# A change to a kernel

A Trainium2 kernel in raw Bass. Each change is traced through the code before it is run; then its result is given, and at the end why.

## The inputs

From the reference program:

~~~python
D_MODEL = 1024
BATCH = 1
SEQ = 256
DEPTH = 2
D_MIX = D_MODEL
HEAD_DIM = 64
A_HEADS = 6
A_DIM = A_HEADS * HEAD_DIM
IDX_HEADS = 4
IDX_DIM = 64
TOPK_MAX = 256
Q_BLOCK = 128
B_HEADS = 6
B_DK = 64
B_DV = 64
B_DIM = B_HEADS * B_DV
HGRN_CHUNK = 64
C_GROUPS = 4
C_DIM = D_MIX - A_DIM - B_DIM
C_GROUP_DIM = C_DIM // C_GROUPS
C_CHUNK = 128
ROPE_THETA = 10000.0
F_DENSE = 2816
N_EXPERTS = 8
TOP_K = 2
F_EXPERT = 3584
N_DENSE = (DEPTH + 1) // 2
N_MOE = DEPTH // 2
EPS = 1e-6
IN_WIDTHS = (A_DIM, HEAD_DIM, HEAD_DIM, IDX_HEADS * IDX_DIM, IDX_DIM, IDX_HEADS, B_HEADS * B_DK, B_HEADS * B_DK, B_HEADS * B_DV, B_HEADS * B_DV, 2 * C_DIM)
IN_DIM = sum(IN_WIDTHS)
NSA_HEADS = 6
NSA_KV_GROUPS = 2
NSA_REP = NSA_HEADS // NSA_KV_GROUPS
N_BRANCH = 3
CMP_LEN = 32
CMP_STRIDE = 16
CMP_HIDDEN = 2 * HEAD_DIM
SEL_BLOCK = 64
SEL_TOP_N = 16
WINDOW = 512
NSA_Q_BLOCK = 32
MLA_HEADS = 5
MLA_Q_RANK = 256
MLA_KV_RANK = 128
MLA_NOPE_DIM = 64
MLA_ROPE_DIM = 32
MLA_V_DIM = 64
def setup_inputs(seed=0):
    out = dict(first_inputs(seed))
    for name, value in second_inputs(seed + 1).items():
        if name != "x":
            out[name + "_2"] = value
    return out
def setup_inputs(seed=0):
    import zlib
    import numpy as np
    out = dict(_drawn_inputs(seed))
    spreads = {}
    factors = {'hgrn_out_norm': 5.238,
     'gmlp_vnorm_g': 7.005,
     'gmlp_vnorm_b': 5.12,
     'gmlp_b_s': 7.888,
     'ln1_gain_2': 2.981,
     'cmp_pos_k_2': 8.0,
     'cmp_pos_v_2': 11.847,
     'mla_q_norm_2': 8.0,
     'mla_kv_norm_2': 8.0,
     'ret_gn_gain_2': 6.437,
     'ln2_gain_2': 4.414}
    for name, (base, spread) in spreads.items():
        noise = np.random.default_rng([zlib.crc32(name.encode()), seed]).standard_normal(out[name].shape)
        drawn = base * np.exp(spread * noise) if base else spread * noise
        out[name] = __import__('jax').numpy.asarray(drawn.astype(out[name].dtype))
    for name, factor in factors.items():
        out[name] = (out[name] * factor).astype(out[name].dtype)
    return out
~~~

## The kernel

This version passes the check below. Parts that the changes do not touch are left out, as marked.

~~~python
from contextlib import ExitStack
import numpy as np
import concourse.bass as bass
from concourse import mybir
F32 = mybir.dt.float32
I32 = mybir.dt.int32
ALU = mybir.AluOpType
ACT = mybir.ActivationFunctionType
AX = mybir.AxisListType.X
P = 128
S = 256
D = 1024
KD = D // P
DEPTH = 2
HD = 64
# ... lines 16 to 19 left out
F_DENSE, F_EXPERT, D_FF, NE = 2816, 3584, 4096, 8
SLOTS, SLOT = 7, 4096
# ... lines 22 to 54 left out
    def rates(theta, dim, heads, at, width=P):
# ... lines 56 to 89 left out
    for tile, name, rows in ((0, "c", 8), (0, "g_norm_mix", 16), (0, "g_norm_ffn", 16), (0, "g_final", 8),
                             (0, "ln1_gain_2", 16), (0, "ln2_gain_2", 16), (0, "final_gain_2", 8),
                             (0, "mla_q_norm_2", 4), (0, "mla_kv_norm_2", 2), (0, "hgrn_lb_logits", 6),
                             (1, "b_ada", 96), (2, "cmp_pos_k_2", 32), (2, "cmp_pos_v_2", 32)):
# ... lines 94 to 96 left out
    for name, rows in (("onorm", 2), ("ret_gain", 6)):
# ... lines 98 to 114 left out
def ffn_groups(width):
    return [(f, min(512, width - f)) for f in range(0, width, 512)]
# ... lines 117 to 122 stand in the diff
    for layer in range(DEPTH):
        out = before
# ... lines 125 to 146 left out
    for layer in range(DEPTH):
        after += [("in2", layer, i) for i in range(3)] + [("cmp", layer)] + [("in2", layer, i) for i in range(3, 5)]
        after += [("mla", layer), ("in2", layer, 5), ("in2", layer, 6), ("decay", layer)] + [("out2", layer, h) for h in range(2)]
        n = D_FF // 512
        for kind in ("sup", "sdown"):
# ... lines 152 to 163 stand in the diff
        self.known, self.names, self.last = known, {}, {}
# ... lines 165 to 176 left out
def program(nc, given, out, known, stop=None, dumps=None):
    count = Counts(known)
    up, at, now = count.up, count.at, count.now
    with ExitStack() as ctx:
        def sb(name, shape, dt=F32):
            return ctx.enter_context(nc.sbuf_tensor(name, shape, dt))
        def sem(name):
            return ctx.enter_context(nc.semaphore(name))
        ring = sb("ring", [P, SLOTS, SLOT])
# ... lines 186 to 189 left out
        hT = sb("hT", [P, KD, S])
        mixT = sb("mixT", [P, KD, S])
# ... lines 192 to 201 left out
        acc = ctx.enter_context(nc.psum_tensor("acc", [P, 4, 512], F32))
        wrk = ctx.enter_context(nc.psum_tensor("wrk", [P, 4, 512], F32))
# ... lines 204 to 222 left out
        landed = [sem(f"landed{i}") for i in range(SLOTS)]
        freed_by_pe = sem("freed_by_pe")
        freed_by_dve = sem("freed_by_dve")
        pe_done, act_done = sem("pe_done"), sem("act_done")
        dve_done, pool_done = sem("dve_done"), sem("pool_done")
        ffn_silu = sem("ffn_silu")
        ffn_act = sem("ffn_act")
        ffn_read = sem("ffn_read")
        picked = sem("picked")
        pick_turned = sem("pick_turned")
        pick_ready = sem("pick_ready")
        gathered = sem("gathered")
        tokens_ready = sem("tokens_ready")
        rows_ready = sem("rows_ready")
        scattered = sem("scattered")
# ... lines 238 to 244 stand in the diff
        weights_summed, tokens_summed, acts_summed = sem("weights_summed"), sem("tokens_summed"), sem("acts_summed")
        produced, first_kept, combined = sem("produced"), sem("first_kept"), sem("combined")
        z_ready, squared, fallen = sem("z_ready"), sem("squared"), sem("fallen")
        first_picked = sem("first_picked")
        quarters_picked = sem("quarters_picked")
        last_rows, last_weights, last_share = sem("last_rows"), sem("last_weights"), sem("last_share")
        out_landed = sem("out_landed")
        free, counts = {}, {"pe": 0, "dve": 0}
        UP_TILES = F_EXPERT // P
        FREED = len(EXPERTS)
# ... lines 255 to 262 left out
        for n, item in enumerate(BEFORE):
            note(n, item)
        before_experts = dict(counts)
        for i, item in enumerate(EXPERTS):
# ... lines 267 to 272 left out
        for i, item in enumerate(AFTER):
# ... lines 274 to 276 left out
        def freeing(item):
            assert free[PLACE[item]][0] is freed_by_pe
            return free[PLACE[item]][1]
        def slot_of(item):
            return ring[:, PLACE[item] % SLOTS, :]
        def w_cols(item, width):
            return slot_of(item)[:, 0:KD * width].rearrange("p (k f) -> p k f", k=KD)
        def by_rows(w):
            return w.rearrange("(k p) f -> p k f", p=P)
# ... lines 286 to 354 left out
        total = [0] * SLOTS
        for n, item in enumerate(BEFORE):
# ... lines 357 to 364 stand in the diff
            land[n] = total[n % SLOTS]
        def landing(item):
            n = PLACE[item]
# ... lines 368 to 388 left out
        m_order = sb("m_order", [1, NE], I32)
        ORDERED = 18
        block = ctx.enter_context(nc.Block())
        stops = {}
        def body_sync(sp):
# ... lines 394 to 396 left out
            for n, item in enumerate(BEFORE):
                if stop is not None and n >= stop[0]:
                    break
                if n == 4:
# ... lines 401 to 403 left out
                    sp.dma_start(const[:, REST], g["consts"][:, REST]).then_inc(rest_landed, 16)
                if n >= SLOTS:
                    sp.wait_ge(*free_of(n - SLOTS))
# ... lines 407 to 441 stand in the diff
                    for place, src in loads(item):
                        sp.dma_start(place, src).then_inc(landed[n % SLOTS], 16)
        accv = acc[:, :, :].rearrange("p b (h t) -> p (b h) t", t=S)
        T0, T1 = slice(0, P), slice(P, S)
        ident, ones, headsum = K("ident"), K("ones"), K("headsum")
# ... lines 447 to 683 left out
        def norm_act(act, tag, x_ready, scale_of, shift_of, place=None, wait_scale=(), between=lambda: None):
# ... lines 685 to 923 left out
        Z = lambda o, *shape: carve(SCR, o, *shape)
# ... lines 925 to 1041 left out
            dve.tensor_copy(b["place"], head_sum(b)).then_inc(dve_done, up("dve", "head out", tag, head))
# ... lines 1043 to 1497 left out
        DOWN_GROUPS = ffn_groups(F_DENSE)
# ... lines 1499 to 1857 left out
        m_rows = Z(5120, 2, D)
        m_pick, m_wpick, m_wpickT = Z(7168, 2, S), Z(7680, 2, S), Z(8192, 2, S)
# ... lines 1860 to 1863 left out
        m_part = Z(9072, 2, 4)
# ... lines 1865 to 1873 stand in the diff
        in_routes = Z(9124, 6, NE + 1)
        in_gate, in_pos = in_routes[:, 0:2, :], in_routes[:, 2:4, :]
        m_count, m_true, o_rank, o_over = Z(9178, NE), Z(9186, NE), Z(9194, NE), Z(9202, NE - 1)
        o_more, o_same, o_here = (Z(9210 + 64 * i, NE, NE) for i in range(3))
# ... lines 1878 to 1884 stand in the diff
        flat_wrk = wrk[:, :, :].rearrange("p b n -> p (b n)")
        def first_tile(g):
            return EXPERT_GROUPS[g][0] // P
        def tiles_of(g):
            return EXPERT_GROUPS[g][1] // P
# ... lines 1890 to 1895 left out
        def expert_rows(item):
            return slot_of(item).rearrange("p (j d) -> p j d", d=D)
        def item_ks(item):
            n = SLOT // EXPERT_GROUPS[item[1]][1]
# ... lines 1900 to 1905 stand in the diff
            return slice(2 * P * (j // 2) + j % 2, 2 * P * (j // 2) + 2 * P, 2)
        y_sum = mixT
        MOE = tile_base("moe", 0)
        flat_mix = mixT[:, :, :].rearrange("p k t -> p (k t)")
        flat_acc = acc[:, :, :].rearrange("p b n -> p (b n)")
# ... lines 1911 to 1954 left out
                dve.tensor_tensor(m_cmp[2 + t], m_cmp[2 + t], K("before").rearrange("p (a b) -> p a b", a=NE), ALU.mult)\
# ... lines 1956 to 2000 left out
        def order_dve(dve):
# ... lines 2002 to 2007 left out
            dve.tensor_tensor(o_same, o_same, K("before").rearrange("p (a b) -> p a b", a=NE), ALU.mult).then_inc(ordered, 1)
# ... lines 2009 to 2031 left out
            dve.wait_ge(ordered, 16)
# ... lines 2033 to 2055 stand in the diff
                    for kind, lo in (("egate", 0), ("eup", S)):
                        for item in expert_items(kind, g):
                            w = expert_cols(item)
                            for k, at_ in item_ks(item):
                                mm = pe.matmul(wrk[:, j % 4, lo:lo + width], w[:, at_, tile_columns(g, j)], hT[:, k, 0:width],
                                               start=(k == 0), stop=(k == KD - 1))
                        if kind == "eup":
                            mm.then_inc(general_up, 1)
                        elif j == tiles_of(g) - 1:
# ... lines 2065 to 2071 stand in the diff
                if g == n_groups - 1:
                    for b in range(blocks):
                        for t in range(2):
# ... lines 2075 to 2081 stand in the diff
                            for j in range(4):
                                mm = pe.matmul(acc[:, 2 * b + n, :], E_ACT[g % 2][:, 4 * item[2] + j, b * P:(b + 1) * P],
# ... lines 2084 to 2091 stand in the diff
                        mm = pe.matmul(wrkv[:, k, 0:width], m_h[:, t, k * P:(k + 1) * P], m_pick[:, t, 0:width],
# ... lines 2093 to 2103 stand in the diff
                    for b in range(blocks):
                        mm = pe.matmul(accv[:, k, :], m_rows[:, b, k * P:(k + 1) * P], m_wpickT[:, b, :],
# ... lines 2106 to 2113 stand in the diff
                mm = pe.matmul(accv[:, k, :], m_rows[:, 0, k * P:(k + 1) * P], m_wpickT[:, 0, :], start=True, stop=True)
                if k % 2:
# ... lines 2116 to 2138 stand in the diff
            def pick(e):
                for t in range(2):
# ... lines 2141 to 2149 stand in the diff
                    dve.wait_ge(ffn_silu, e * UP_TILES + (MOE + i + 1))
                    dve.tensor_tensor(E_ACT[g % 2][:, j, 0:width], F_SIL[:, i % 4, 0:width], wrk[:, i % 4, S:S + width], ALU.mult)\
                       .then_inc(ffn_act, 1)
                dve.wait_ge(pick_turned, e + 1)
                pick(e + 1)
                dve.wait_ge(scattered, e + 1)
                dve.tensor_tensor(y_sum[:, :, :], accv, y_sum[:, :, :], ALU.add).then_inc(share_added, 1)
            order_dve(dve)
            dve.memset(mixT[:, :, :], 0.0).then_inc(share_added, 1)
# ... lines 2159 to 2166 stand in the diff
        moved = acc[:, 2:4, :].rearrange("p b (k t) -> p (b k) t", t=P)
        moved_out = acc[:, 2:4, :].rearrange("p b (h t) -> p (b h) t", t=S)
# ... lines 2169 to 2175 stand in the diff
            return light(e) or middle(e)
# ... lines 2177 to 2179 left out
            return slice(half * LIGHT, half * LIGHT + LIGHT)
# ... lines 2181 to 2199 stand in the diff
                    mm = pe.matmul(moved[:, k, 0:room(e)], m_h[:, t, k * P:(k + 1) * P], m_pick[:, t, 0:room(e)],
                                   start=(t == 0), stop=(t == 1))
# ... lines 2202 to 2215 stand in the diff
            def rise(e, g):
                for kind, lo in (("egate", GATE_AT), ("eup", UP_AT)):
                    banks_read(e, g, kind)
                    for item in expert_items(kind, g):
                        arrive(e, item)
                        w = expert_cols(item)
                        for k, at_ in item_ks(item):
# ... lines 2223 to 2228 stand in the diff
                for kind, lo in (("egate", GATE_AT), ("eup", UP_AT)):
                    banks_read(e, g, kind)
                    for item in expert_items(kind, g):
# ... lines 2232 to 2251 left out
                        else:
                            quarters()
# ... lines 2254 to 2264 stand in the diff
                mm.then_inc(light_turned, 1)
            def fall(e, g):
                pe.wait_ge(light_ready, thin_slice(e, g) + 1)
                for item in expert_items("edown", g):
                    arrive(e, item)
                    w = expert_rows(item)
                    for h in range(2):
                        for j in range(4):
                            at_ = (4 * item[2] + j) * P
                            mm = pe.matmul(acc[:, h, :], H_TURNED[:, g % 2, at_:at_ + P], w[:, j, h * 512:(h + 1) * 512],
                                           start=(g == 0 and item[2] == 0 and j == 0), stop=(g == E_LAST and j == 3), skip_group_check=True)
                    mm.then_inc(freed_by_pe, 1)
            def fall_light(e, g):
# ... lines 2278 to 2280 left out
                for item in expert_items("edown", g):
# ... lines 2282 to 2304 left out
                    else:
# ... lines 2306 to 2311 stand in the diff
            def scatter_half(e, half):
                if thin(e):
                    for i in range(2):
                        for d in range(2):
                            rows, at_ = rows_at(e, d), (2 * half + i) * P
# ... lines 2317 to 2326 left out
                else:
                    for i in range(4):
                        at_ = (4 * half + i) * P
                        mm = pe.matmul(moved_out[:, i, :], m_rows[:, 0, at_:at_ + P], m_wpickT[:, 0, :], start=True, stop=True)
# ... lines 2331 to 2339 stand in the diff
                    scatter_half(e - 1, 0)
                turn_light(e, 0)
                up_(e, 1)
                if e:
                    pe.wait_ge(share_added, 2 * e - 1)
                    scatter_half(e - 1, 1)
# ... lines 2346 to 2370 stand in the diff
                for d in range(2):
                    mm = pe.matmul(accv[:, 4 * d + i, :], m_rows[rows_at(NE - 1, d), 0, i * P:i * P + P],
# ... lines 2373 to 2375 left out
        def experts_few_act(act):
# ... lines 2377 to 2383 stand in the diff
                blocks = 2 if middle(e) else 1
# ... lines 2385 to 2399 stand in the diff
                        weights(e)
            tokens(0)
            for e in range(NE):
# ... lines 2403 to 2411 stand in the diff
                for t in range(2):
                    dve.tensor_scalar(m_pick[:, t, 0:room(e)], K("slot_ids")[:, 0:room(e)], pos_[:, t, e:e + 1], None, ALU.is_equal)\
                       .then_inc(picked, 1)
# ... lines 2415 to 2425 left out
            def share(e, half):
# ... lines 2427 to 2434 left out
                else:
                    dve.wait_ge(share_added, 2 * e - 2)
                    dve.tensor_tensor(y, more, y, ALU.add).then_inc(share_added, 1)
# ... lines 2438 to 2444 stand in the diff
                    dve.wait_ge(gathered, e + 1)
# ... lines 2446 to 2463 stand in the diff
                general(eng)
            with eng.Else():
# ... lines 2466 to 2644 left out
        STEPS_FIRST = ("p nq0", "p nks", "p nvw0", "r nq0", "p nvw1", "r nks", "p nq1")
        BESIDE = (("p nkw", "r nq1"), ("p nvs0", "r nkw", "p nvs1"), ("p nkc",), ("p nq2", "r nkc"), ("p nvc", "r nq2"),
# ... lines 2647 to 2651 left out
        STEPS = STEPS_FIRST + tuple(step for steps in BESIDE for step in steps)
# ... lines 2653 to 3296 left out
    _, count = written(None, arrays, _bacc)
    nc, _ = written(count.names, arrays, _bacc)
    r = _run(nc, [{f"in_{name}_dram": a for name, a in arrays.items()}], core_ids=[0])
    return r.results[0]["out_0_dram"]
~~~

## The check

Each version is built for the chip and then run in the instruction-level simulator with its race detector on. The run must end, and the outputs must be finite and agree with the reference within bounds. A version can fail by a data race, a semaphore race, a deadlock, NaN or inf, wrong values, a read of memory that it has not written, or a refusal by the build. The simulator fills memory that was never written with NaN and refuses most reads of bytes that still belong to an earlier tile.

## Change 1, to the kernel above

~~~diff
--- before.py
+++ after.py
@@ -117,6 +117,20 @@
 EXPERT_GROUPS = [(0, F_EXPERT % 1024)] + [(f, 1024) for f in range(F_EXPERT % 1024, F_EXPERT, 1024)]
 def expert_items(kind, g):
     return [(kind, g, b) for b in range(EXPERT_GROUPS[g][1] // 512)]
+WIDE_GROUPS = [(0, 2048), (2048, F_EXPERT - 2048)]
+def wide_items(kind, g):
+    return [(kind, g, b) for b in range(KD * WIDE_GROUPS[g][1] // SLOT if kind != "wdown" else WIDE_GROUPS[g][1] // 512)]
+def wide_pieces(item):
+    kind, g, b = item
+    w = WIDE_GROUPS[g][1]
+    pieces, o = [], SLOT * b
+    while o < SLOT * (b + 1):
+        k, c = divmod(o, w)
+        rows = max(1, (SLOT * (b + 1) - o) // w) if c == 0 else 1
+        n = min(w - c, SLOT * (b + 1) - o) if rows == 1 else w
+        pieces.append((o - SLOT * b, k, rows, c, n))
+        o += rows * n
+    return pieces
 def stream_items():
     before = [("ada", 0, i) for i in range(4)]
     experts, after = [], []
@@ -152,12 +166,17 @@
             for i in range(n):
                 after += [(kind, layer, i), (kind + "room", layer, i)]
     assert len(experts) % SLOTS == 0
-    return before, experts, after
-BEFORE, EXPERTS, AFTER = stream_items()
+    odd = []
+    for g in range(len(WIDE_GROUPS)):
+        odd += wide_items("wgate", g) + wide_items("wup", g) + wide_items("wdown", g)
+    assert len(odd) == len(experts)
+    return before, experts, odd, after
+BEFORE, EXPERTS, ODD_EXPERTS, AFTER = stream_items()
 FIRST_EXPERT = len(BEFORE)
 FIRST_AFTER = FIRST_EXPERT + NE * len(EXPERTS)
 PLACE = {item: n for n, item in enumerate(BEFORE)}
 PLACE.update({item: FIRST_EXPERT + n for n, item in enumerate(EXPERTS)})
+PLACE.update({item: FIRST_EXPERT + n for n, item in enumerate(ODD_EXPERTS)})
 PLACE.update({item: FIRST_AFTER + n for n, item in enumerate(AFTER)})
 class Counts:
     def __init__(self, known):
@@ -238,7 +257,7 @@
         share_added = sem("share_added")
         ordered = sem("ordered")
         light_turned, light_ready = sem("light_turned"), sem("light_ready")
-        general_up = sem("general_up")
+        general_up, wide_gated = sem("general_up"), sem("wide_gated")
         d_first_sums, d_weight_sums, d_token_sums = sem("d_first_sums"), sem("d_weight_sums"), sem("d_token_sums")
         d_produced, d_first_kept = sem("d_produced"), sem("d_first_kept")
         d_combined = sem("d_combined")
@@ -357,8 +376,17 @@
             total[n % SLOTS] += 16 * len(loads(item))
             land[n] = total[n % SLOTS]
         at_experts = list(total)
+        def expert_landed(item):
+            own = ODD_EXPERTS if item[0][0] == "w" else EXPERTS
+            mine = [other for other in own if PLACE[other] % SLOTS == PLACE[item] % SLOTS]
+            upto = [16 * expert_dmas(other) for other in mine]
+            return sum(upto[:mine.index(item) + 1]), sum(upto)
+        def expert_dmas(item):
+            return len(wide_pieces(item)) if item[0] in ("wgate", "wup") else 1
+        EVEN_LANDS = [16 * (len(EXPERTS) // SLOTS)] * SLOTS
+        ODD_LANDS = [sum(16 * expert_dmas(item) for item in ODD_EXPERTS if PLACE[item] % SLOTS == i) for i in range(SLOTS)]
         for i in range(SLOTS):
-            total[i] += 16 * NE * (len(EXPERTS) // SLOTS)
+            total[i] += NE // 2 * (EVEN_LANDS[i] + ODD_LANDS[i])
         for i, item in enumerate(AFTER):
             n = FIRST_AFTER + i
             total[n % SLOTS] += 16 * len(loads(item))
@@ -407,35 +435,43 @@
                 for place, src in loads(item):
                     sp.dma_start(place, src).then_inc(landed[n % SLOTS], 16)
             if stop is None:
-                sources = {"egate": g["moe_w_gate"], "eup": g["moe_w_up"], "edown": g["moe_w_down"]}
+                sources = {"egate": g["moe_w_gate"], "eup": g["moe_w_up"], "edown": g["moe_w_down"],
+                           "wgate": g["moe_w_gate"], "wup": g["moe_w_up"], "wdown": g["moe_w_down"]}
                 def expert_load(item, n, which):
                     kind, g_, b = item
-                    f, w = EXPERT_GROUPS[g_]
+                    f, w = (WIDE_GROUPS if kind[0] == "w" else EXPERT_GROUPS)[g_]
                     src = sources[kind][0][which]
-                    if kind == "edown":
+                    if kind in ("edown", "wdown"):
                         f += 512 * b
-                        rows = 2 if w == 1024 else 1
+                        rows = 2 if w > 512 else 1
                         sp.dma_start(ring[:, n % SLOTS, :].rearrange("p (b x) -> p b x", b=4 // rows),
                                      src[f:f + 512].rearrange("(b p j) d -> p b (j d)", p=P, j=rows)).then_inc(landed[n % SLOTS], 16)
+                    elif kind in ("wgate", "wup"):
+                        for o, k, rows, c, m in wide_pieces(item):
+                            sp.dma_start(ring[:, n % SLOTS, o:o + rows * m].rearrange("p (k f) -> p k f", k=rows),
+                                         by_rows(src)[:, k:k + rows, f + c:f + c + m]).then_inc(landed[n % SLOTS], 16)
                     else:
                         ks = SLOT // w
                         sp.dma_start(ring[:, n % SLOTS, :].rearrange("p (k f) -> p k f", k=ks),
                                      by_rows(src)[:, ks * b:ks * b + ks, f:f + w]).then_inc(landed[n % SLOTS], 16)
+                def expert_wait(i, e, odd):
+                    s, v, d = free[FIRST_EXPERT + i - SLOTS + (0 if i >= SLOTS else len(EXPERTS))]
+                    back = 0 if i >= SLOTS else d
+                    sp.wait_ge(s, e * (2 * d) + (v + odd * d - back))
                 for i, item in enumerate(EXPERTS):
                     sp.wait_ge(*free_of(FIRST_EXPERT + i - SLOTS))
                     expert_load(item, FIRST_EXPERT + i, 0)
                 sp.wait_ge(ordered, ORDERED)
-                with sp.Fori(1, NE) as e:
-                    which = sp.value_load(m_order[0:1, bass.ds(e, 1)], min_val=0, max_val=NE - 1)
-                    for i, item in enumerate(EXPERTS):
-                        n = FIRST_EXPERT + i
-                        if i >= SLOTS:
-                            s, v, d = free[n - SLOTS]
-                            sp.wait_ge(s, e * d + v)
-                        else:
-                            s, v, d = free[n - SLOTS + len(EXPERTS)]
-                            sp.wait_ge(s, e * d + (v - d))
-                        expert_load(item, n, which)
+                which = sp.value_load(m_order[0:1, 1:2], min_val=0, max_val=NE - 1)
+                for i, item in enumerate(ODD_EXPERTS):
+                    expert_wait(i, 0, 1)
+                    expert_load(item, FIRST_EXPERT + i, which)
+                with sp.Fori(1, NE // 2) as e:
+                    for odd, items in ((0, EXPERTS), (1, ODD_EXPERTS)):
+                        which = sp.value_load(m_order[0:1, bass.ds(e * 2 + odd, 1)], min_val=0, max_val=NE - 1)
+                        for i, item in enumerate(items):
+                            expert_wait(i, e, odd)
+                            expert_load(item, FIRST_EXPERT + i, which)
                 for i, item in enumerate(AFTER):
                     n = FIRST_AFTER + i
                     sp.wait_ge(*free_of(n - SLOTS))
@@ -1865,9 +1901,10 @@
         m_many = sb("m_many", [1, NE], I32)
         m_any = sb("m_any", [1, 1], I32)
         LIGHT = HD
-        HEAVY = NE // 2 - 1
+        WIDE = NE // 2 - 2
+        LAST_LIGHT = 6
         HEAVY_AT = 4
-        OVER = (P + 0.4) / HEAVY
+        OVER = (P + 0.4) / WIDE
         MIDDLE = LIGHT + HD // 2
         THIRTY = HD // 2
         all_routes = Z(9088, 4, NE + 1)
@@ -1878,7 +1915,7 @@
         o_part = Z(9402, 6, NE * NE).rearrange("p i (q e) -> p i q e", q=NE)
         o_wide = Z(11834, NE)
         M_SIL, M_ACT, M_TURNED = Z(0, 768), Z(768, 768), Z(1536, 2, 768)
-        L_SIL, L_ACT, L_TURNED = Z(9786, 512), Z(10298, 512), Z(10810, 2, 512)
+        L_SIL, L_ACT, L_TURNED = Z(11842, D), Z(6144, D), Z(9786, 2, D)
         H_SIL, H_ACT, H_TURNED = Z(2048, D), Z(11842, D), Z(0, 2, D)
         E_ACT = [Z(0, 8, S), Z(9786, 8, S)]
         GATE_AT, UP_AT = 0, 1024
@@ -1900,6 +1937,8 @@
             return [(n * item[2] + i, i) for i in range(n)]
         def last_item(kind, g):
             return expert_items(kind, g)[-1]
+        def last_of(odd, part, g):
+            return (wide_items("w" + part, range(len(WIDE_GROUPS))[g]) if odd else expert_items("e" + part, range(len(EXPERT_GROUPS))[g]))[-1]
         def tile_columns(g, j):
             if tiles_of(g) == 4:
                 return slice(j * P, (j + 1) * P)
@@ -2033,23 +2072,36 @@
             dve.tensor_copy(m_order[:, :], in_routes[0:1, 4, 0:NE]).then_inc(ordered, 1)
             dve.tensor_scalar(m_many[:, :], in_routes[0:1, 5, 0:NE], P + 0.5, None, ALU.is_gt).then_inc(ordered, 1)
             dve.wait_ge(ordered, ORDERED)
-        def by_count(eng, e, body):
-            many = eng.value_load(m_many[0:1, bass.ds(e, 1)], min_val=0, max_val=1)
+        def by_count(eng, pair, odd, body):
+            many = eng.value_load(m_many[0:1, bass.ds(pair * 2 + odd, 1)], min_val=0, max_val=1)
             with eng.If(many == 0):
-                body(e, 1)
+                body(pair, odd, 1)
             with eng.Else():
-                body(e, 2)
+                body(pair, odd, 2)
+        def wide_first(g):
+            return WIDE_GROUPS[g][0] // P
+        def wide_tiles(g):
+            return WIDE_GROUPS[g][1] // P
+        def wide_act(j):
+            return E_ACT[j // 8][:, j % 8, :]
+        def wide_columns(kind, g, k, c, n, step=1):
+            w = WIDE_GROUPS[g][1]
+            b, at_ = divmod(k * w + c, SLOT)
+            assert at_ + (n - 1) * step < SLOT
+            return slot_of((kind, g, b))[:, at_:at_ + (n - 1) * step + 1:step]
+        def wide_tile(kind, g, k, j):
+            return wide_columns(kind, g, k, 2 * P * (j // 2) + j % 2, P, 2)
         def experts_any_pe(pe):
             n_groups = len(EXPERT_GROUPS)
             base = MOE
-            def arrive(e, item):
-                n = PLACE[item]
-                mine = (n - FIRST_EXPERT) // SLOTS + 1
-                pe.wait_ge(landed[n % SLOTS], e * (16 * (len(EXPERTS) // SLOTS)) + (at_experts[n % SLOTS] + 16 * mine))
-            def rise(e, g, width):
+            def arrive(pair, odd, item):
+                n = PLACE[item] % SLOTS
+                here, _ = expert_landed(item)
+                pe.wait_ge(landed[n], pair * (EVEN_LANDS[n] + ODD_LANDS[n]) + (at_experts[n] + odd * EVEN_LANDS[n] + here))
+            def rise(pair, e, g, width):
                 for kind in ("egate", "eup"):
                     for item in expert_items(kind, g):
-                        arrive(e, item)
+                        arrive(pair, 0, item)
                 for j in range(tiles_of(g)):
                     i = first_tile(g) + j
                     pe.wait_ge(ffn_act, e * UP_TILES + (base + i - 3))
@@ -2065,7 +2117,45 @@
                             mm.then_inc(freed_by_pe, len(expert_items(kind, g)))
                 pe.wait_ge(ffn_act, e * UP_TILES + (base + first_tile(g) + tiles_of(g)))
                 pe.transpose(wrk[:, 0, 0:P], ident, ident).then_inc(freed_by_pe, len(expert_items("eup", g)))
-            def fall(e, g, blocks):
+            def wide_rise(pair, e, g, width):
+                first, tiles = wide_first(g), wide_tiles(g)
+                if g == 0:
+                    pe.wait_ge(ffn_act, e * UP_TILES + base)
+                for kind, lo in (("wgate", 0), ("wup", S)):
+                    for item in wide_items(kind, g):
+                        arrive(pair, 1, item)
+                    if kind == "wup":
+                        pe.wait_ge(ffn_silu, e * UP_TILES + (base + first + tiles))
+                    for j in range(tiles):
+                        if j >= 4:
+                            pe.wait_ge(ffn_silu if kind == "wgate" else ffn_act, e * UP_TILES + (base + first + j - 3))
+                        for k in range(KD):
+                            mm = pe.matmul(wrk[:, j % 4, lo:lo + width], wide_tile(kind, g, k, j), hT[:, k, 0:width],
+                                           start=(k == 0), stop=(k == KD - 1))
+                        mm.then_inc(wide_gated if kind == "wgate" else general_up, 1)
+                    if kind == "wup":
+                        pe.wait_ge(ffn_act, e * UP_TILES + (base + first + tiles))
+                    pe.transpose(wrk[:, 0, S:S + P], ident, ident)\
+                      .then_inc(freed_by_pe, len(wide_items(kind, g)))
+            def wide_fall(pair, e, g, blocks):
+                if g == 0:
+                    pe.wait_ge(share_added, e + 1)
+                if g == len(WIDE_GROUPS) - 1:
+                    for b in range(blocks):
+                        for t in range(2):
+                            mm = pe.transpose(wrk[:, 3, b * S + t * P:b * S + (t + 1) * P], m_wpick[:, t, b * P:(b + 1) * P], ident)
+                    mm.then_inc(pick_turned, 1)
+                for item in wide_items("wdown", g):
+                    arrive(pair, 1, item)
+                    w = expert_rows(item)
+                    for b in range(blocks):
+                        for n in range(2):
+                            for j in range(4):
+                                mm = pe.matmul(acc[:, 2 * b + n, :], wide_act(4 * item[2] + j)[:, b * P:(b + 1) * P],
+                                               w[:, j, n * 512:(n + 1) * 512], start=(g == 0 and item[2] == 0 and j == 0),
+                                               stop=(g == len(WIDE_GROUPS) - 1 and j == 3), skip_group_check=True)
+                    mm.then_inc(freed_by_pe, 1)
+            def fall(pair, e, g, blocks):
                 pe.wait_ge(ffn_act, e * UP_TILES + (base + first_tile(g) + tiles_of(g)))
                 if g == 0:
                     pe.wait_ge(share_added, e + 1)
@@ -2075,7 +2165,7 @@
                             mm = pe.transpose(wrk[:, 3, b * S + t * P:b * S + (t + 1) * P], m_wpick[:, t, b * P:(b + 1) * P], ident)
                     mm.then_inc(pick_turned, 1)
                 for item in expert_items("edown", g):
-                    arrive(e, item)
+                    arrive(pair, 0, item)
                     w = expert_rows(item)
                     for b in range(blocks):
                         for n in range(2):
@@ -2084,8 +2174,9 @@
                                                w[:, j, n * 512:(n + 1) * 512], start=(g == 0 and item[2] == 0 and j == 0),
                                                stop=(g == n_groups - 1 and j == 3), skip_group_check=True)
                     mm.then_inc(freed_by_pe, 1)
-            def expert(e, blocks):
+            def expert(pair, odd, blocks):
                 width = blocks * P
+                e = pair * 2 + odd
                 pe.wait_ge(picked, e * 4 + 4)
                 for k in range(KD):
                     for t in range(2):
@@ -2093,11 +2184,16 @@
                                        start=(t == 0), stop=(t == 1))
                 mm.then_inc(gathered, 1)
                 pe.wait_ge(tokens_ready, e + 1)
-                for g in range(n_groups + 1):
-                    if g < n_groups:
-                        rise(e, g, width)
-                    if g >= 1:
-                        fall(e, g - 1, blocks)
+                if odd:
+                    for g in range(len(WIDE_GROUPS)):
+                        wide_rise(pair, e, g, width)
+                        wide_fall(pair, e, g, blocks)
+                else:
+                    for g in range(n_groups + 1):
+                        if g < n_groups:
+                            rise(pair, e, g, width)
+                        if g >= 1:
+                            fall(pair, e, g - 1, blocks)
                 pe.wait_ge(pick_ready, e + 1)
                 pe.wait_ge(rows_ready, e + 1)
                 for k in range(KD):
@@ -2106,8 +2202,9 @@
                                        start=(b == 0), stop=(b == blocks - 1))
                 mm.then_inc(scattered, 1)
             pe.wait_ge(ordered, ORDERED)
-            with pe.Fori(0, NE) as e:
-                by_count(pe, e, expert)
+            with pe.Fori(0, NE // 2) as pair:
+                for odd in range(2):
+                    by_count(pe, pair, odd, expert)
             pe.wait_ge(last_rows, 1)
             pe.wait_ge(last_weights, 1)
             for k in JOINT_ORDER:
@@ -2116,23 +2213,29 @@
                     mm.then_inc(last_share, 1)
         def experts_any_act(act):
             n = len(EXPERT_GROUPS)
-            def expert(e, blocks):
+            def expert(pair, odd, blocks):
                 width = blocks * P
+                e = pair * 2 + odd
                 act.wait_ge(gathered, e + 2)
                 act.activation(hT[:, :, 0:width], wrkv[:, :, 0:width], ACT.Copy).then_inc(tokens_ready, 1)
-                for i in range(UP_TILES):
+                for g in range(len(WIDE_GROUPS) if odd else 0):
+                    for j in range(wide_tiles(g)):
+                        act.wait_ge(wide_gated, pair * UP_TILES + (wide_first(g) + j + 1))
+                        act.activation(wide_act(j)[:, 0:width], wrk[:, j % 4, 0:width], ACT.Silu).then_inc(ffn_silu, 1)
+                for i in range(0 if odd else UP_TILES):
                     act.wait_ge(general_up, e * UP_TILES + (i + 1))
                     act.wait_ge(ffn_act, e * UP_TILES + (MOE + i - 3))
                     act.activation(F_SIL[:, i % 4, 0:width], wrk[:, i % 4, 0:width], ACT.Silu).then_inc(ffn_silu, 1)
                 act.wait_ge(pick_turned, e + 1)
                 act.activation(m_wpickT[:, 0:blocks, :].rearrange("p b t -> p (b t)"), wrk[:, 3, 0:blocks * S], ACT.Copy)\
                    .then_inc(pick_ready, 1)
-                act.wait_ge(freed_by_pe, e * FREED + freeing(last_item("edown", n - 1)))
+                act.wait_ge(freed_by_pe, e * FREED + freeing(last_of(odd, "down", -1)))
                 act.activation(m_rows[:, 0:blocks, :].rearrange("p b d -> p (b d)"), flat_acc[:, 0:blocks * D], ACT.Copy)\
                    .then_inc(rows_ready, 1)
             act.wait_ge(ordered, ORDERED)
-            with act.Fori(0, NE) as e:
-                by_count(act, e, expert)
+            with act.Fori(0, NE // 2) as pair:
+                for odd in range(2):
+                    by_count(act, pair, odd, expert)
             act.wait_ge(share_added, NE + 1)
             act.activation(m_rows[:, 0, 0:1], m_rows[:, 0, 0:1], ACT.Copy).then_inc(last_rows, 1)
         def experts_any_dve(dve):
@@ -2141,9 +2244,15 @@
                     pos_, gate_ = (v[:, t, bass.ds(e, 1)] for v in (in_pos, in_gate))
                     dve.tensor_scalar(m_pick[:, t, :], K("slot_ids"), pos_, None, ALU.is_equal).then_inc(picked, 1)
                     dve.tensor_scalar(m_wpick[:, t, :], K("slot_ids"), pos_, gate_, ALU.is_equal, ALU.mult).then_inc(picked, 1)
-            def expert(e, blocks):
+            def expert(pair, odd, blocks):
                 width = blocks * P
-                for i in range(UP_TILES):
+                e = pair * 2 + odd
+                for g in range(len(WIDE_GROUPS) if odd else 0):
+                    for j in range(wide_tiles(g)):
+                        dve.wait_ge(general_up, e * UP_TILES + (wide_first(g) + j + 1))
+                        dve.wait_ge(ffn_silu, e * UP_TILES + (MOE + wide_first(g) + j + 1))
+                        dve.tensor_tensor(wide_act(j)[:, 0:width], wide_act(j)[:, 0:width], wrk[:, j % 4, S:S + width], ALU.mult).then_inc(ffn_act, 1)
+                for i in range(0 if odd else UP_TILES):
                     g, j = tile_at(i)
                     if j == 0 and g >= 2:
                         dve.wait_ge(freed_by_pe, e * FREED + freeing(last_item("edown", g - 2)))
@@ -2159,8 +2268,9 @@
             dve.wait_ge(share_added, 1)
             dve.wait_ge(gathered, 1)
             pick(0)
-            with dve.Fori(0, NE) as e:
-                by_count(dve, e, expert)
+            with dve.Fori(0, NE // 2) as pair:
+                for odd in range(2):
+                    by_count(dve, pair, odd, expert)
             dve.wait_ge(share_added, NE + 1)
             dve.memset(m_wpickT[:, 0, :], 0.0).then_inc(last_weights, 1)
         E_LAST = len(EXPERT_GROUPS) - 1
@@ -2169,7 +2279,15 @@
         def tile_of(e, i):
             return MOE + e * UP_TILES + i
         def light(e):
+            return e % 2 == 1 or e == LAST_LIGHT
+        def wide(e):
             return e % 2 == 1
+        def slices_of(e):
+            return len(WIDE_GROUPS) if wide(e) else len(EXPERT_GROUPS)
+        def few_first(e, g):
+            return wide_first(g) if wide(e) else first_tile(g)
+        def few_tiles(e, g):
+            return wide_tiles(g) if wide(e) else tiles_of(g)
         def middle(e):
             return not light(e) and e != HEAVY_AT
         def thin(e):
@@ -2181,19 +2299,21 @@
         def quarter(c):
             return slice(c * THIRTY, c * THIRTY + THIRTY)
         def thin_slice(e, g):
-            return e * (E_LAST + 1) + g
+            return sum(slices_of(i) for i in range(e)) + g
         def half_width(g):
             return EXPERT_GROUPS[g][1] // 2
         def quarter_width(g):
             return EXPERT_GROUPS[g][1] // 4
         def thin_width(e, g):
+            if wide(e):
+                return WIDE_GROUPS[g][1] // 2
             if not thin(e):
                 return EXPERT_GROUPS[g][1]
             return half_width(g) + (quarter_width(g) if middle(e) else 0)
         def held_by(e):
             return (L_SIL, L_ACT, L_TURNED) if light(e) else (M_SIL, M_ACT, M_TURNED) if middle(e) else (H_SIL, H_ACT, H_TURNED)
-        def expert_freed(e, kind, g):
-            return freed_by_pe, e * FREED + freeing(last_item(kind, g))
+        def expert_freed(e, part, g):
+            return freed_by_pe, e * FREED + freeing(last_of(wide(e), part, g))
         def gather_pe(pe, e):
             for k in range(KD):
                 for t in range(2):
@@ -2202,14 +2322,14 @@
             mm.then_inc(gathered, 1)
         def experts_few_pe(pe):
             def arrive(e, item):
-                at_ = PLACE[item]
-                mine = (at_ - FIRST_EXPERT) // SLOTS + 1
-                pe.wait_ge(landed[at_ % SLOTS], e * (16 * (len(EXPERTS) // SLOTS)) + (at_experts[at_ % SLOTS] + 16 * mine))
+                at_ = PLACE[item] % SLOTS
+                here, _ = expert_landed(item)
+                pe.wait_ge(landed[at_], (e + 1) // 2 * EVEN_LANDS[at_] + e // 2 * ODD_LANDS[at_] + at_experts[at_] + here)
             def banks_read(e, g, kind):
-                if kind == "egate":
-                    pe.wait_ge(ffn_silu, tile_of(e, first_tile(g)))
+                if kind in ("egate", "wgate"):
+                    pe.wait_ge(ffn_silu, tile_of(e, few_first(e, g)))
                 else:
-                    pe.wait_ge(ffn_act, tile_of(e, first_tile(g)))
+                    pe.wait_ge(ffn_act, tile_of(e, few_first(e, g)))
                     turned_before = thin_slice(e, g)
                     if turned_before:
                         pe.wait_ge(light_ready, turned_before)
@@ -2223,6 +2343,21 @@
                             for c in range(EXPERT_GROUPS[g][1] // 512):
                                 mm = pe.matmul(flat_wrk[:, lo + c * 512:lo + (c + 1) * 512], hT[:, k, 0:P], w[:, at_, c * 512:(c + 1) * 512],
                                                start=(k == 0), stop=(k == KD - 1), skip_group_check=True)
+                        mm.then_inc(freed_by_pe, 1)
+            def rise_wide(e, g):
+                places = (((0, 0, 512, 0), (1, 1024, 512, 0), (0, 512, 512, 512), (1, 1536, 512, 512)) if g == 0 else
+                          ((0, 0, 512, 0), (1, 1024, 512, 0), (0, 512, 256, 512), (1, 768, 256, 512)))
+                for kind, lo in (("wgate", GATE_AT), ("wup", UP_AT)):
+                    banks_read(e, g, kind)
+                    for item in wide_items(kind, g):
+                        arrive(e, item)
+                        for o, k, rows, c0, m in wide_pieces(item):
+                            for i in range(rows):
+                                for h, c, n, at_ in places:
+                                    if c0 <= c and c + n <= c0 + m:
+                                        mm = pe.matmul(flat_wrk[h * HD:h * HD + HD, lo + at_:lo + at_ + n], hT[:, k + i, 0:HD],
+                                                       wide_columns(kind, g, k + i, c, n), start=(k + i == 0), stop=(k + i == KD - 1),
+                                                       skip_group_check=True)
                         mm.then_inc(freed_by_pe, 1)
             def rise_light(e, g):
                 n2, n4 = half_width(g), quarter_width(g)
@@ -2254,11 +2389,11 @@
                             mm = halves()
                         mm.then_inc(freed_by_pe, 1)
             def turn_columns(e, g, c):
-                if tiles_of(g) == 4:
+                if few_tiles(e, g) == 4:
                     return slice(c * P, (c + 1) * P)
                 return slice(2 * P * (c // 2) + c % 2, 2 * P * (c // 2) + 2 * P, 2)
             def turn_light(e, g):
-                pe.wait_ge(ffn_act, tile_of(e, first_tile(g) + tiles_of(g)))
+                pe.wait_ge(ffn_act, tile_of(e, few_first(e, g) + few_tiles(e, g)))
                 held = held_by(e)[1]
                 for c in range(thin_width(e, g) // P):
                     mm = pe.transpose(flat_wrk[:, UP_AT + c * P:UP_AT + (c + 1) * P], held[:, turn_columns(e, g, c)], ident)
@@ -2306,6 +2441,24 @@
                         quarters()
                         mm = halves()
                     mm.then_inc(freed_by_pe, 1)
+            def fall_wide(e, g):
+                pe.wait_ge(light_ready, thin_slice(e, g) + 1)
+                turned = L_TURNED[:, g % 2, :]
+                for item in wide_items("wdown", g):
+                    arrive(e, item)
+                    w = expert_rows(item)
+                    for j in range(4):
+                        pair, odd = divmod(4 * item[2] + j, 2)
+                        if g == 0:
+                            side, block = divmod(pair, 4)
+                        else:
+                            side, block = ((0, 0), (0, 1), (0, 2), (1, 2), (1, 0), (1, 1))[pair]
+                        at_ = (2 * block + odd) * P + side * HD
+                        for h in range(2):
+                            mm = pe.matmul(acc[h * HD:h * HD + HD, 0, :], turned[:, at_:at_ + HD], w[:, j, h * 512:(h + 1) * 512],
+                                           start=(g == 0 and item[2] == 0 and j == 0), stop=(g == len(WIDE_GROUPS) - 1 and j == 3),
+                                           skip_group_check=True)
+                    mm.then_inc(freed_by_pe, 1)
             def gather(e):
                 pe.wait_ge(picked, 4 * e)
                 gather_pe(pe, e)
@@ -2331,9 +2484,34 @@
                         if i == 2:
                             mm.then_inc(scattered, 1)
                 mm.then_inc(scattered, 1)
-            for e in range(NE):
+            def picks(e):
+                if e:
+                    pe.wait_ge(share_added, 2 * e)
+                pe.wait_ge(picked, 4 * e + 2)
+                for t in range(2):
+                    mm = pe.transpose(acc[:, 2, t * P:(t + 1) * P], m_wpick[:, t, 0:P], ident)
+                if middle(e):
+                    pe.wait_ge(quarters_picked, 2 * sum(middle(i) for i in range(e + 1)))
+                    for t in range(2):
+                        mm = pe.transpose(acc[:, 2, S + t * P:S + (t + 1) * P], m_wpick[:, t, P:S], ident)
+                mm.then_inc(pick_turned, 1)
+            def wide_expert(e):
+                rise_wide(e, 0)
+                pe.wait_ge(rows_ready, e)
+                scatter_half(e - 1, 0)
+                turn_light(e, 0)
+                pe.wait_ge(share_added, 2 * e - 1)
+                scatter_half(e - 1, 1)
+                fall_wide(e, 0)
+                rise_wide(e, 1)
+                picks(e)
+                turn_light(e, 1)
+                if e + 1 < NE:
+                    pe.wait_ge(pick_ready, e + 1)
+                    gather(e + 1)
+                fall_wide(e, 1)
+            def narrow_expert(e):
                 up_, down_ = (rise_light, fall_light) if thin(e) else (rise, fall)
-                pe.wait_ge(tokens_ready, e + 1)
                 up_(e, 0)
                 if e:
                     pe.wait_ge(rows_ready, e)
@@ -2346,25 +2524,21 @@
                 down_(e, 0)
                 turn_light(e, 1)
                 up_(e, 2)
-                if e:
-                    pe.wait_ge(share_added, 2 * e)
-                pe.wait_ge(picked, 4 * e + 2)
-                for t in range(2):
-                    mm = pe.transpose(acc[:, 2, t * P:(t + 1) * P], m_wpick[:, t, 0:P], ident)
-                if middle(e):
-                    pe.wait_ge(quarters_picked, 2 * sum(middle(i) for i in range(e + 1)))
-                    for t in range(2):
-                        mm = pe.transpose(acc[:, 2, S + t * P:S + (t + 1) * P], m_wpick[:, t, P:S], ident)
-                mm.then_inc(pick_turned, 1)
+                picks(e)
                 down_(e, 1)
                 turn_light(e, 2)
                 up_(e, 3)
                 down_(e, 2)
                 turn_light(e, 3)
-                if e + 1 < NE:
-                    pe.wait_ge(pick_ready, e + 1)
-                    gather(e + 1)
+                pe.wait_ge(pick_ready, e + 1)
+                gather(e + 1)
                 down_(e, 3)
+            for e in range(NE):
+                pe.wait_ge(tokens_ready, e + 1)
+                if wide(e):
+                    wide_expert(e)
+                else:
+                    narrow_expert(e)
             pe.wait_ge(last_rows, 1)
             pe.wait_ge(last_weights, 1)
             for i in range(4):
@@ -2377,7 +2551,7 @@
             def tokens(e):
                 act.wait_ge(gathered, e + 1)
                 if e:
-                    act.wait_ge(*expert_freed(e - 1, "eup", E_LAST))
+                    act.wait_ge(*expert_freed(e - 1, "up", -1))
                 act.activation(hT[:, :, 0:room(e)], moved[:, :, 0:room(e)], ACT.Copy).then_inc(tokens_ready, 1)
             def weights(e):
                 act.wait_ge(pick_turned, e + 1)
@@ -2385,15 +2559,17 @@
                 act.activation(m_wpickT[:, 0:blocks, :].rearrange("p b t -> p (b t)"), acc[:, 2, 0:blocks * S], ACT.Copy)\
                    .then_inc(*((pick_ready, 1) if e + 1 < NE else (last_weights, 1)))
             def gates(e, g, place, width):
-                act.wait_ge(*expert_freed(e, "egate", g))
-                act.wait_ge(ffn_act, tile_of(e, first_tile(g)))
-                act.activation(place[:, 0:width], flat_wrk[:, GATE_AT:GATE_AT + width], ACT.Silu).then_inc(ffn_silu, tiles_of(g))
+                act.wait_ge(*expert_freed(e, "gate", g))
+                act.wait_ge(ffn_act, tile_of(e, few_first(e, g)))
+                act.activation(place[:, 0:width], flat_wrk[:, GATE_AT:GATE_AT + width], ACT.Silu).then_inc(ffn_silu, few_tiles(e, g))
             def slices(e):
-                for g in range(E_LAST + 1):
+                for g in range(slices_of(e)):
                     gates(e, g, held_by(e)[0], thin_width(e, g))
+                    if wide(e) and g:
+                        weights(e)
                     act.wait_ge(light_turned, thin_slice(e, g) + 1)
                     if g >= 2:
-                        act.wait_ge(*expert_freed(e, "edown", g - 2))
+                        act.wait_ge(*expert_freed(e, "down", g - 2))
                     turned, n = held_by(e)[2], thin_width(e, g)
                     act.activation(turned[:, g % 2, 0:n], flat_wrk[:, UP_AT:UP_AT + n], ACT.Copy).then_inc(light_ready, 1)
                     if g == 2:
@@ -2403,9 +2579,9 @@
                 slices(e)
                 if e + 1 < NE:
                     tokens(e + 1)
-                act.wait_ge(*expert_freed(e, "edown", E_LAST))
-                wide = 512 if light(e) else 512 + S if middle(e) else D
-                act.activation(m_rows[:, 0, 0:wide], flat_acc[:, 0:wide], ACT.Copy)\
+                act.wait_ge(*expert_freed(e, "down", -1))
+                n = 512 if light(e) else 512 + S if middle(e) else D
+                act.activation(m_rows[:, 0, 0:n], flat_acc[:, 0:n], ACT.Copy)\
                    .then_inc(*((rows_ready, 1) if e + 1 < NE else (last_rows, 1)))
         def experts_few_dve(dve):
             def pick_tokens(e, pos_):
@@ -2438,7 +2614,7 @@
             def after_slice(e, g):
                 if g == 0 and e:
                     share(e, 0)
-                if g == 1:
+                if g == (0 if wide(e) else 1):
                     if e:
                         share(e, 1)
                     pick_weights(e)
@@ -2446,18 +2622,19 @@
                     if e + 1 < NE:
                         pick_tokens(e + 1, in_pos)
             def slices(e):
-                for g in range(E_LAST + 1):
-                    dve.wait_ge(ffn_silu, tile_of(e, first_tile(g) + tiles_of(g)))
-                    dve.wait_ge(*expert_freed(e, "eup", g))
+                for g in range(slices_of(e)):
+                    dve.wait_ge(ffn_silu, tile_of(e, few_first(e, g) + few_tiles(e, g)))
+                    dve.wait_ge(*expert_freed(e, "up", g))
                     if thin_slice(e, g):
                         dve.wait_ge(light_turned, thin_slice(e, g))
                     silu, held, _ = held_by(e)
                     n = thin_width(e, g)
-                    dve.tensor_tensor(held[:, 0:n], silu[:, 0:n], flat_wrk[:, UP_AT:UP_AT + n], ALU.mult).then_inc(ffn_act, tiles_of(g))
+                    dve.tensor_tensor(held[:, 0:n], silu[:, 0:n], flat_wrk[:, UP_AT:UP_AT + n], ALU.mult).then_inc(ffn_act, few_tiles(e, g))
                     after_slice(e, g)
             order_dve(dve)
             for e in range(NE):
                 slices(e)
+            dve.wait_ge(share_added, 2 * NE - 2)
         def by_most(eng, few, general):
             most = eng.value_load(m_any[0:1, 0:1], min_val=0, max_val=1)
             with eng.If(most == 1):
~~~

### Trace

**1. Hunks in order.**
- `WIDE_GROUPS`, `wide_items`, `wide_pieces`: F cut 2048+1536; ring slot layout.
- `ODD_EXPERTS` shares the `PLACE` range of `EXPERTS`.
- `wide_gated`: one new semaphore.
- `expert_landed`, `EVEN_LANDS`, `ODD_LANDS`: `landed[]` totals.
- `expert_load`, `expert_wait`, SP loop in pairs: `ring`, `freed_by_pe`.
- `WIDE`, `LAST_LIGHT`, `OVER`: routing limit. `L_SIL`, `L_ACT`, `L_TURNED` move within `SCR`.
- `last_of`; general path (`by_count`, `wide_rise`, `wide_fall`, ACT and DVE bodies): `wrk`, `acc`, `E_ACT`.
- Few path: `light`, `wide`, `few_first`, `thin_slice`, `rise_wide`, `fall_wide`, `picks`, `wide_expert`, `narrow_expert`, ACT `slices`, DVE `after_slice`, and a last `share_added` wait.

**2. Item counts.** `EXPERT_GROUPS` gives 512,1024,1024,1024, so 7 items per kind and 21 in all. Wide: gates 8·2048/4096 = 4 and 3, ups the same, downs 4 and 3: also 21, so the assert holds. Tiles are 16+12 = 28 = `UP_TILES`.

**3. Pieces.** For w=2048 each item is one piece of two k rows. For w=1536: b=0 gives (0,k0,2 rows) and (3072,k2,c 0..1023); b=1 gives (0,k2,c 1024..1535), (512,k3,2 rows), (3584,k5,c 0..511); b=2 gives (0,k5,c 512..1535) and (1024,k6,2 rows). Each ends at 4096, so the DMA counts are 2,3,2. Every k row is covered once, and `divmod(k*w+c, SLOT)` in `wide_columns` agrees: k=2, c=1024 gives slot piece 1, offset 0.

**4. Landing counts.** Gate pieces of group 1 stand at positions 12,13,14 (slots 3,4,5), ups at 15,16,17 (slots 6,0,1). `ODD_LANDS` is therefore 80,64,48,64,80,64,64. Few `arrive` at e=1 adds one EVEN; at e=2 one EVEN and one ODD; at e=7 four EVEN and three ODD. Each wait is for an item's full sum. Could the next load of that slot fill the count early? `expert_wait` holds it until the PE frees the slot. The Trainium skill's DMA page warns that only the full count means landed, and the full sum is what is awaited.

**5. Freeing.** For i≥7, `e*(2*d) + v + odd*d` is expert 2e+odd's own count; for i<7 one d is subtracted, giving the previous expert. At pair 0, odd, i=0 the value is the last-seven position of expert 0. Wide increments run gate0 4, up0 4, down0 4, gate1 3, up1 3, down1 3, in list order, in both paths. Gate0 and half of up0 fit in seven slots; position 7 waits only on position 0, freed before it is needed. No cycle. The `note` lines building `free` are left out; `freeing` shows one PE counter.

**6. `rise_wide` banks.** Group 0: partitions 0–63 take columns 0..1023 and 64–127 take 1024..2047, in 512-column banks. Group 1: upper and lower halves are 0..767 and 1024..1535 plus 768..1023, 768 columns each. Each place fits one piece per k: at k=2 columns 1024.. come from the second piece, at k=5 columns 0..511 from the first. Does one start clear another group? The two halves of a bank lie in different quadrants, and the Trainium skill's PSUM page makes the clear per bank × quadrant. Each bank-half has one group. All 128 partitions of width 1024 or 768 are written before ACT or DVE read.

**7. Transposes and `fall_wide`.** Down rows of tile q are 256·(q//2)+2p+q%2. `turn_columns` takes the stride-2 columns of each 256 block. Group 0: pair 5 gives side 1, block 1, columns 1280..1535, correct. Group 1: pair 3 (768..1023) lies at side 1, offset 512, block 2, as the table says; pairs 4,5 are side 1 blocks 0,1. Row matches column throughout. Output `acc[h*HD...,0,:]` matches ACT's copy of 512 columns for a light expert.

**8. L buffers now reused by e=5,6,7.** Can `L_SIL` of e=6 overwrite an unread one? `gates` waits `ffn_act` for all earlier tiles. `L_ACT`: DVE waits `light_turned >= thin_slice`. `L_TURNED`: ACT's row copy waits for the previous expert's last down item. `L_SIL` and `H_ACT` share 11842..12866: e=5's gate is freed by the PE after `turn_light(4,3)`. `L_ACT` at 6144..7168 is `m_rows[:,1,:]`, and the printed few-path accesses use only block 0. Closed.

**9. Wide order, e=1.** PE rises 0, waits `rows_ready >= 1`, scatters half 0, turns, waits `share_added >= 1`, scatters half 1, falls, rises 1, calls `picks`. DVE after slice 0 does both shares, `pick_weights`, waits `gathered >= 2`, picks tokens. `picks` waits `share_added >= 2` and `picked >= 6`. ACT at g=1 does gates, then `weights`, which needs `pick_turned`: PE signals it before `turn_light(1,1)`, which needs only DVE. `gather` follows `pick_ready`, so acc bank 2 is read first. At e=7 no gather, and weights raise `last_weights`. `m_wpick` is rewritten only after a scatter issued later than the previous `picks`. No deadlock, no unordered access.

**10. Even, light e=6.** `quarters_picked` uses `middle(i)` afresh. `tokens(7)` waits the last even up; `tokens(6)` the last odd up. `narrow_expert`'s ungated gather is reached only for e≤6. The rank-to-place lines are left out, so whether the fourth largest expert stands at place 6 cannot be read. `WIDE = 2` matches the two places besides 0 that are not light, 2 and 4.

**11. General path, `wide_rise`.** After the gate tiles the transpose writes `wrk[:, 0, S:S+P]`. Tile 15 waited only for `ffn_silu` through tile 11, while ACT's Silu of tile 12 reads bank 0. The next line waiting for all Silus comes afterwards, in the `wup` turn. So on that path a PE write and an ACT read share bank 0, at disjoint columns, with no order between them; the PSUM page calls any same bank × quadrant overlap a collision. PE does eight matmuls of tile 15 first, so an actual overlap is not certain. This path runs only when `most == 1`, more than the allowed number of experts over their limits. `OVER` with `WIDE` tightens that limit; the routing counts are not printed.

**12. Other general details.** `E_ACT` is rewritten for group 1 only after PE issued group 0's falls and the new gates. `wide_gated` counts 28 per pair, `general_up` 28 per expert. Operands are legal: strided stationary, f32 PSUM.

**13. Weighing.** The few path holds on every printed line; its riskiest new access is `L_SIL`/`L_ACT` reuse across e=5,6,7, closed by the `ffn_act` and `light_turned` waits. The one fault found lies in the general branch, whose execution depends on routing. If the drawn inputs keep the few branch, a pass is expected; otherwise a bank conflict is the first candidate.

Verdict before the run: it passes the check (chance of passing: 70 in 100).

### Result

The version passed the check.

## Why change 1 passed

A near version failed with a data race:

~~~text
RaceCondition: Single-core race (core 0)
READ(mixT) without proper synchronization with prior op WRITE(mixT) which is DVE instruction #1005, but this READ is only synchronized with DVE instructions through #1004.
Prior Instruction I-18350 : DVE TensorTensor wait:S[share_added]>=12 out=[dt.float32@mixT_set+512:[[2048, 128], [1024, 2], [1, 512]]] in=[dt.float32@acc_set+1024:[[2048, 128], [1, 1024]], dt.float32@mixT_set+512:[[2048, 128], [1024, 2], [1, 512]]] op=AluOpType.add  update:S[share_added]++1
[cut]
~~~

From that version to this one:

~~~diff
--- before.py
+++ after.py
@@ -2635,4 +2635,5 @@
             for e in range(NE):
                 slices(e)
+            dve.wait_ge(share_added, 2 * NE - 2)
         def by_most(eng, few, general):
             most = eng.value_load(m_any[0:1, 0:1], min_val=0, max_val=1)
~~~

The place that nearly broke is the end of the few path on DVE. `share(7, 1)` adds expert 6's second half into `mixT` and brings `share_added` from 13 to 14. The change moves a wide expert's second share from after slice 1 to after slice 0, where the first already stood (`if g == (0 if wide(e) else 1):`).

In the kernel before the change, expert 7 had slices 2 and 3 left. Slice 3's `light_turned` and last-up waits came from PE work after PE's `share_added >= 14`, so DVE learned of the add. Now only slice 1 remains. Its waits rest on `rise_wide(7, 1)`, after `share_added >= 13` but before `picks(7)` waits for 14.

`dve.wait_ge(share_added, 2 * NE - 2)` waits for 14 itself. The near version lacked that line. Its message names the add with `wait:S[share_added]>=12` (2·7−2) into `mixT`, and a READ synchronized only through #1004, likely the share before it. The reader is cut off; likely a later DVE instruction.

The rule is in the message: the read needs synchronization with the write. The Trainium skill's VectorE page agrees: the DRAIN does not make a same-engine read-after-write safe without a semaphore.

On a chip. No chip run of this version is shown, and a pass in the simulator leaves that open.

The trace in hindsight. The forecast was right, but the trace did not weigh the line that decides it. Step 1 names "a last `share_added` wait" and no later step returns to it. Step 9 traced e=1 and did not follow DVE past the last expert; step 13 put the risk in the `L_SIL`/`L_ACT` reuse.

Step 5 is imprecise where it says "Gate0 and half of up0 fit in seven slots": seven slots hold four gate items and three of the four up items. Its conclusion stands.

Step 10's open rank-to-place question rests on left-out lines; the pass shows only that these inputs work. Step 11's possible same-bank overlap in `wide_rise` is still in the passing version; the near version's message comes from the few path, so these inputs do not run that branch.

To carry over. When a change shortens a loop's last trip or moves an accumulation earlier in it, check which later wait on the same engine told it that the final write had completed, and whether one still does.
